# A change to a kernel

A Trainium2 kernel in raw Bass for eight cores. Each change is traced through the code before it is run; then its result is given, and at the end why.

## The inputs

From the reference program:

~~~python
D_MODEL = 1024
BATCH = 8
SEQ = 2048
DEPTH = 1
DEC_BATCH = 128
DEC_SEQ = 1
PAST_LEN = 16384
D_A = D_MODEL // 2
G_A = 4
GC_A = D_A // G_A
WINDOWS = (2, 4, 8, 16)
POOL_BUF = max(WINDOWS) - 1
D_B = D_MODEL // 2
G_B = 4
C_B = D_B // G_B
CHUNK = 128
D_IN = 2 * D_A + 3 * D_B + 2 * D_MODEL
EPS = 1e-6
def setup_inputs(seed: int = 0) -> dict:
    key = jax.random.key(seed)
    ks = jax.random.split(key, 24)
    f = jnp.float32
    nrm = lambda k, s, sc: jax.random.normal(k, s, f) * sc
    return {
        "x_prompt": nrm(ks[0], (BATCH, SEQ, D_MODEL), 1.0),
        "x_sample": nrm(ks[1], (DEC_BATCH, DEC_SEQ, D_MODEL), 1.0),
        "state_pool": nrm(ks[2], (DEPTH, DEC_BATCH, POOL_BUF, D_A), 0.6),
        "c_prompt": nrm(ks[3], (BATCH, D_MODEL), 1.0),
        "c_sample": nrm(ks[4], (DEC_BATCH, D_MODEL), 1.0),
        "w_ada": nrm(ks[5], (DEPTH, D_MODEL, 3 * D_MODEL), 0.5 * D_MODEL ** -0.5),
        "b_ada": nrm(ks[6], (DEPTH, 3 * D_MODEL), 0.02),
        "norm_gain": 1.0 + nrm(ks[7], (DEPTH, D_MODEL), 0.05),
        "w_in": nrm(ks[8], (DEPTH, D_MODEL, D_IN), D_MODEL ** -0.5),
        "pool_w": nrm(ks[9], (DEPTH, G_A, GC_A, GC_A), GC_A ** -0.5),
        "pool_b": nrm(ks[10], (DEPTH, G_A, GC_A), 0.02),
        "pool_scale": 1.0 + nrm(ks[11], (DEPTH, D_A), 0.1),
        "sgu_ln_g": 1.0 + nrm(ks[12], (DEPTH, D_B), 0.05),
        "sgu_ln_b": nrm(ks[13], (DEPTH, D_B), 0.02),
        "sgu_w": nrm(ks[14], (DEPTH, G_B, CHUNK, CHUNK), CHUNK ** -0.5),
        "sgu_b": 1.0 + nrm(ks[15], (DEPTH, G_B, CHUNK), 0.1),
        "w_branch_a": nrm(ks[16], (DEPTH, D_A, D_MODEL), D_A ** -0.5),
        "w_branch_b": nrm(ks[17], (DEPTH, D_B, D_MODEL), D_B ** -0.5),
        "w_out": nrm(ks[18], (DEPTH, D_MODEL, D_MODEL), D_MODEL ** -0.5),
        "final_gain": 1.0 + nrm(ks[19], (D_MODEL,), 0.05),
    }
~~~

## The kernel

This version passes the check below. Parts that the changes do not touch are left out, as marked.

~~~python
import numpy as np
import concourse.bass as bass
import concourse.mybir as mybir
from concourse.bass_utils import run_bass_kernel_spmd
F32, BF16 = mybir.dt.float32, mybir.dt.bfloat16
AF = mybir.ActivationFunctionType
ALU = mybir.AluOpType
D = 1024
T = 2048
NS = 16
DA = 512
DIN = 4608
PBUF = 15
EPS = 1e-6
WINDOWS = (2, 4, 8, 16)
C_A, C_GA, C_U, C_V, C_GB, C_MA, C_MB = 0, 512, 1024, 1536, 2048, 2560, 3584
NCOL = NS + T
PIECES = ((0, 414), (414, 828), (828, 1240), (1240, 1652), (1652, 2064))
PCOL = 414
SAMPLE = 16
K_SHIFT, K_SCALE, K_NG, K_PB, K_PSC, K_LNG, K_LNB, K_W00, K_INVC, K_ALL = 0, 8, 16, 24, 28, 32, 36, 40, 44, 108
NC_MOD, NC_GATE = 17, 33
SBUF_BASE = 16512
SBUF_LIMIT = 229344
O_HT = SBUF_BASE
O_XHI = O_HT + 8 * NCOL * 2
O_C = O_XHI + 8 * D * 4
O_UG = O_C + 8 * NCOL * 2
O_SGA = O_UG + 4 * NCOL * 2
O_RING = O_SGA + 4 * NCOL * 2
N_SLOT, SLOT = 7, 8192
O_CONST = O_RING + N_SLOT * SLOT
TEMP = 14464
O_TEMP = SBUF_LIMIT - TEMP
WEIGHTS = ("scale0", "scale1", "shift0", "shift1", "a", "v", "u", "gb", "ga",
           "ma0", "mb0", "bab0", "ma1", "mb1", "bab1", "gate0", "gate1", "out0", "out1")
class Count:
    def __init__(self):
        self.total, self.place = {}, {}
    def up(self, sem, key, by=1):
        self.total[sem] = self.total.get(sem, 0) + by
        self.place[sem, key] = self.total[sem]
        return by
    def at(self, sem, key):
        return self.place.get((sem, key), 1)
class Waits:
    def __init__(self, engine):
        self.engine, self.passed = engine, {}
    def wait_ge(self, sem, value):
        if self.passed.get(sem.name, 0) < value:
            self.engine.wait_ge(sem, value)
            self.passed[sem.name] = value
# ... lines 53 to 61 left out
    for half in range(2):
# ... lines 63 to 68 left out
def emit(count):
    nc = bass.Bass("TRN2", target_bir_lowering=False)
    def din(name, shape, dt=F32):
        return nc.dram_tensor(name, list(shape), dt, kind="ExternalInput").ap()
    def dout(name, shape, dt=F32):
        return nc.dram_tensor(name, list(shape), dt, kind="ExternalOutput").ap()
# ... lines 75 to 77 left out
    cT_l = din("cT_l", [128, 8 * NC_GATE])
# ... lines 79 to 92 left out
    k_ident = din("k_ident", [128, 128])
# ... lines 94 to 101 left out
    def sb(name, shape, dt, at):
        return nc.alloc_sbuf_tensor_at(name, list(shape), dt, offset=at)
    hT = sb("hT", [128, 8, NCOL], BF16, O_HT)
    ug = sb("ug", [128, 4, NCOL], BF16, O_UG)
    sga = sb("sga", [128, 4, NCOL], BF16, O_SGA)
    vn = sb("vn", [128, 16, 512], BF16, O_C)
    apool = sb("apool", [128, 4, NCOL], BF16, O_C + 16384)
    mergedT = sb("mergedT", [128, 8, NCOL], BF16, O_C)
    x_in = ([sb(f"xin{t}", [128, D], F32, O_UG + t * 4096) for t in range(4)]
            + [sb(f"xin{t}", [128, D], F32, O_SGA + (t - 4) * 4096) for t in range(4, 8)]
            + [sb(f"xhi{t}", [128, D], F32, O_XHI + (t - 8) * 4096) for t in range(8, 16)]
            + [sb("xins", [NS, D], F32, O_C + 8192)])
    x_out = ([sb(f"xlo{t}", [128, D], F32, O_HT + t * 4096) for t in range(8)] + x_in[8:16]
             + [sb("xouts", [NS, D], F32, O_SGA + 8192)])
    slot_of = {}
    for n, name in enumerate(WEIGHTS):
        at_ = O_RING + (n % N_SLOT) * SLOT
        if name.startswith("bab"):
            slot_of[name] = sb("w_" + name, [128, 2, 4, 512], BF16, at_)
        elif name[:-1] in ("scale", "shift"):
            slot_of[name] = sb("w_" + name, [128, 4, D], BF16, at_)
        else:
            slot_of[name] = sb("w_" + name, [128, 8, 512], BF16, at_)
    off = [O_CONST]
    def const(name, shape, dt):
        n = {F32: 4, BF16: 2}[dt]
        for d_ in shape[1:]:
            n *= d_
        here = off[0]
        off[0] += (n + 31) // 32 * 32
        assert off[0] <= O_TEMP, (name, off[0] - O_TEMP)
        return sb(name, shape, dt, here)
    ident_f = const("ident_f", [128, 128], F32)
# ... lines 135 to 139 left out
    small = const("small", [128, K_ALL], F32)
    pb2 = const("pb2", [128, 4], F32)
    s1 = const("s1", [128, 8, NC_MOD], F32)
    shift = const("shift", [128, 8, NC_MOD], F32)
    cT = const("cT", [128, 8, NC_GATE], BF16)
    aT = const("aT", [128, 4, 32], F32)
    psumT = const("psumT", [128, 4, NS], F32)
    negh = const("negh", [128, 1], F32)
# ... lines 148 to 150 left out
    xn = [sb(f"xn{i}", [128, D], BF16, (O_TEMP if i < 4 else O_UG) + i % 4 * 2048) for i in range(8)]
    xn_s = sb("xns", [NS, D], BF16, O_C + 12288)
    vg = [sb(f"vg{i}", [128, 512], F32, O_TEMP + 8192 + i * 2048) for i in range(3)]
    cT_f = sb("cTf", [128, 8, NC_GATE], F32, O_TEMP + 8192)
    h_mid = sb("hmid", [128, 8, NS], F32, O_TEMP + 8192 + 2048)
# ... lines 156 to 169 left out
    W_PT = 1040
# ... lines 171 to 180 left out
    banks = [nc.alloc_psum_tensor(f"pbk{i}", [128, 512], F32) for i in range(8)]
    S = {}
    def s(name):
        if name not in S:
            S[name] = nc.alloc_semaphore(name)
        return S[name]
    up, at = count.up, count.at
    w_ada_v = w_ada.rearrange("(k p) n -> p k n", p=128)
# ... lines 189 to 192 left out
    w_from = {"scale0": w_ada_v[:, 0:4, D:2 * D], "scale1": w_ada_v[:, 4:8, D:2 * D],
              "shift0": w_ada_v[:, 0:4, 0:D], "shift1": w_ada_v[:, 4:8, 0:D],
# ... lines 195 to 198 left out
        w_from[name] = w_in_v[:, :, col:col + 512]
    w_last = {"scale0": ("mod", "scale"), "scale1": ("mod", "scale"), "shift0": ("mod", "shift"), "shift1": ("mod", "shift"),
              "a": ("a", 3, 4), "v": ("v", SAMPLE), "u": ("u", 3, 4), "gb": ("gb", 3, 4), "ga": ("ga", 3, 4),
# ... lines 202 to 206 left out
    order = [("const", "first"), ("c",)]
    order += [("W", n) for n in ("scale0", "scale1", "shift0", "shift1", "a", "v")]
    for t in (0, 1, 2, 3, SAMPLE):
        order += [("X", t), ("root", t, t + 1), ("xn", t)]
    order += [("T", 0), ("T", "s"), ("mod", "scale"), ("mod", "shift"), ("E", 0), ("E", "s"), ("a", 0)]
    for b in range(4):
        if b == 3:
            order += [("a", 3), ("a", 4), ("const", "rest")]
        for i in range(4):
            t = 4 * b + i
            if b == 0:
                order += [("X", t + 4), ("root", t + 4, t + 5), ("xn", t + 4)]
                order += [("T", 1), ("E", 1)] if i == 3 else []
            order += [("v", t)]
            if b < 2 and i > 0:
                order += [("X", t + 7)]
            if t > 0:
                order += [("vn", t - 1)]
        if b < 2:
            n = 4 * b + 8
            order += [("X", n + 3), ("root", n, n + 4)] + [("xn", t) for t in range(n, n + 4)]
            order += [("a", b + 1), ("T", b + 2), ("E", b + 2)]
# ... lines 229 to 235 left out
    def next_step(wanted):
        return [steps.pop(0)] if wanted and steps else []
# ... lines 238 to 254 left out
    for half in range(2):
# ... lines 256 to 267 left out
    rows = {t: 128 for t in range(16)} | {SAMPLE: NS}
# ... lines 269 to 272 left out
    bank_of = {}
    def columns(t):
        return slice(0, NS) if t == SAMPLE else slice(NS + t * 128, NS + (t + 1) * 128)
    def last_block(p):
        return (PIECES[p][1] - 1 - NS) // 512
    def x_rows(t):
        return xs if t == SAMPLE else xp[t * 128:(t + 1) * 128, :]
    def pe_program(e):
# ... lines 281 to 283 left out
        def bank(key, sem, by):
            j = n_bank[0] % 8
            n_bank[0] += 1
            if held[j]:
                pe.wait_ge(s(held[j][0]), at(*held[j]))
            held[j], bank_of[key] = (sem, by), banks[j]
            return banks[j]
        def wait_weights(name):
            if name == "v":
                pe.wait_ge(s("d_v_low"), 16)
            pe.wait_ge(s("d_" + name), at("d_" + name, 1))
        def wait_h(b):
            for q in range(b + 1):
                pe.wait_ge(s("hD"), at("hD", (q, 5)))
                pe.wait_ge(s("hA"), at("hA", (q, 7)))
        def feature_major(key, name, j, p, sem, by):
            bk, (c0, c1), w = bank(key, sem, by), PIECES[p], slot_of[name]
            wait_weights(name)
            for k in range(8):
                ins = e.matmul(bk[:, 0:c1 - c0], w[:, k, j * 128:(j + 1) * 128], hT[:, k, c0:c1], start=k == 0, stop=k == 7)
            ins.then_inc(s("bank"), up("bank", key))
        for stage, *at_ in order:
            if stage == "T" and at_[0] == "s":
                bk = bank(("T", "s"), "hS", 0)
                pe.wait_ge(s("ident_b"), at("ident_b", 0))
                pe.wait_ge(s("xn"), at("xn", SAMPLE))
                o = bk[:, :].bitcast(BF16)
                for k in range(8):
                    ins = e.transpose(o[:, k * NS:(k + 1) * NS], xn_s[:, k * 128:(k + 1) * 128], ident_b[0:NS, 0:NS])
                ins.then_inc(s("xT"), up("xT", SAMPLE))
            elif stage == "T":
                b = at_[0]
                views = []
                for q in range(4):
                    bk = bank(("T", b, q), "hD" if q < 3 else "hA", (b, (1, 3, 5, 7)[q]))
                    views.append(bk[:, :].bitcast(BF16))
                pe.wait_ge(s("ident_b"), at("ident_b", 0))
                for i in range(4):
                    t = 4 * b + i
                    pe.wait_ge(s("xn"), at("xn", t))
                    for k in range(8):
                        c0 = (k % 2) * 512 + i * 128
                        ins = e.transpose(views[k // 2][:, c0:c0 + 128], xn[x_order.index(t) % 8][:, k * 128:(k + 1) * 128], ident_b[:, :])
                    ins.then_inc(s("xT"), up("xT", t))
            elif stage == "mod":
                which = at_[0]
                bk = bank(("mod", which), "s1" if which == "scale" else "shift", 0)
                pe.wait_ge(s("silu_c"), at("silu_c", 0))
                wait_weights(which + "0")
                wait_weights(which + "1")
                for n in range(8):
                    for k in range(8):
                        ins = e.matmul(bk[:, n * NC_MOD:(n + 1) * NC_MOD], slot_of[f"{which}{k // 4}"][:, k % 4, n * 128:(n + 1) * 128],
                                       cT[:, k, 0:NC_MOD], start=k == 0, stop=k == 7)
                ins.then_inc(s("bank"), up("bank", ("mod", which)))
            elif stage == "a":
                p = at_[0]
                wait_h(last_block(p))
                pe.wait_ge(s("hS"), at("hS", 0))
                for g in range(4):
                    feature_major(("a", g, p), "a", g, p, "a", (g, p))
            elif stage == "v":
                t = at_[0]
                P = rows[t]
# ... lines 348 to 350 left out
                bk = bank(("v", t), "vg", t)
# ... lines 352 to 354 left out
            elif stage == "tail":
# ... lines 356 to 368 left out
                pe.wait_ge(s("a"), at("a", (3, 4)))
# ... lines 370 to 451 left out
    def act_program(e):
        act = Waits(e)
        def full(key):
            act.wait_ge(s("bank"), at("bank", key))
            return bank_of[key]
        for t in (1, 3):
            e.dma_start(out=x_in[t][:, :], in_=x_rows(t)).then_inc(s(f"d_x{t}"), up(f"d_x{t}", 0, 16))
        for stage, *at_ in order:
# ... lines 460 to 462 left out
            elif stage == "X":
                t = at_[0]
                P = rows[t]
# ... lines 466 to 473 left out
                else:
                    out = xn_s
                e.activation(out[0:P, :], x_in[t][0:P, :], AF.Square, scale=D ** -0.5, accum_out=ss[0:P, t:t + 1]).then_inc(s("xx"), up("xx", t))
            elif stage == "E" and at_[0] != "s":
                b = at_[0]
                act.wait_ge(s("s1"), at("s1", 0))
                act.wait_ge(s("shift"), at("shift", 0))
                act.wait_ge(s("xT"), at("xT", 4 * b + 3))
                for k in (4, 6, 7):
                    view = bank_of["T", b, k // 2][:, :].bitcast(BF16)
                    e.activation(hT[:, k, NS + b * 512:NS + (b + 1) * 512], view[:, (k % 2) * 512:(k % 2 + 1) * 512], AF.Identity,
                                 bias=shift[:, k, 16:17], scale=s1[:, k, 16:17]).then_inc(s("hA"), up("hA", (b, k)))
            elif stage == "a":
                p = at_[0]
                c0, c1 = PIECES[p]
                for g in range(4):
                    bk = full(("a", g, p))
                    if p == 0:
                        e.activation(aT[:, g, 0:16], bk[:, 0:NS], AF.Copy)
                        e.activation(apool[:, g, NS:c1], bk[:, NS:c1], AF.Copy).then_inc(s("a"), up("a", (g, p)))
                    else:
                        if p == 4:
                            e.activation(aT[:, g, 16:32], bk[:, c1 - c0 - 16:c1 - c0], AF.Copy)
                        e.activation(apool[:, g, c0:c1], bk[:, 0:c1 - c0], AF.Copy).then_inc(s("a"), up("a", (g, p)))
# ... lines 498 to 540 left out
            elif stage == "out" and at_[0] != "rows":
                t = at_[0]
                P = rows[t]
# ... lines 544 to 547 left out
    def dve_program(e):
        dve = Waits(e)
        def full(key):
            dve.wait_ge(s("bank"), at("bank", key))
            return bank_of[key]
        def add(out, x, y):
            return e.scalar_tensor_tensor(out, x, 1.0, y, ALU.mult, ALU.add)
        def pool_step(g, half, i):
            w, L = WINDOWS[g], NS + half * 1024
            base = L - (w - (2 << (i - 1))) if i else 0
            if i:
                dve.wait_ge(s("p_step"), at("p_step", (g, half, i - 1)))
            if i <= g:
                far = 1 << i
                c0, dst = L - (w - 2 * far), pt[i % 2]
                if i == 0:
                    if (g, half) != pool_order[0]:
                        before = pool_order[pool_order.index((g, half)) - 1]
                        dve.wait_ge(s("pooled"), at("pooled", before))
                    new, old = apool[:, g, c0:L + 1024], apool[:, g, c0 - 1:L + 1023]
                else:
                    src = pt[(i - 1) % 2]
                    new, old = src[:, c0 - base:L + 1024 - base], src[:, c0 - far - base:L + 1024 - far - base]
                add(dst[:, 0:L + 1024 - c0], new, old).then_inc(s("p_step"), up("p_step", (g, half, i)))
                return
            src = pt[g % 2]
            if half == 0:
                e.tensor_tensor(src[:, 0:16], src[:, 0:16], small[:, K_INVC + g * 16:K_INVC + (g + 1) * 16], ALU.mult).then_inc(
                    s("p_first"), up("p_first", g))
                dve.wait_ge(s("p_first"), at("p_first", g))
            ins = e.scalar_tensor_tensor(apool[:, g, L:L + 1024], apool[:, g, L:L + 1024], -float(w), src[:, 0:1024], ALU.mult, ALU.add)
            if half == 0:
                dve.wait_ge(s("psum"), at("psum", 0))
                ins = e.scalar_tensor_tensor(apool[:, g, 0:NS], aT[:, g, 0:NS], 1.0 - w, psumT[:, g, :], ALU.mult, ALU.add)
            ins.then_inc(s("pooled"), up("pooled", (g, half)))
        for stage, *at_ in order:
# ... lines 584 to 587 left out
            elif stage == "xn":
                t = at_[0]
                P = rows[t]
                dve.wait_ge(s("rr"), at("rr", t))
                out = xn_s if t == SAMPLE else xn[x_order.index(t) % 8]
                e.tensor_scalar(out[0:P, :], x_in[t][0:P, :], rr[0:P, t:t + 1], None, ALU.mult).then_inc(s("xn"), up("xn", t))
            elif stage == "mod":
                bk = full(("mod", at_[0]))
                view = bk[:, 0:8 * NC_MOD].rearrange("p (k c) -> p k c", c=NC_MOD)
                dve.wait_ge(s("d_small"), 16)
                if at_[0] == "scale":
                    e.tensor_tensor(s1[:, :, :], view, small[:, K_SCALE:K_SCALE + 8].rearrange("p (k o) -> p k o", o=1).to_broadcast(
                        [128, 8, NC_MOD]), ALU.add).then_inc(s("scale"), up("scale", 0))
                    dve.wait_ge(s("scale"), at("scale", 0))
                    e.scalar_tensor_tensor(s1[:, :, :], s1[:, :, :], 1.0, small[:, K_NG:K_NG + 8].rearrange("p (k o) -> p k o", o=1).to_broadcast(
                        [128, 8, NC_MOD]), ALU.add, ALU.mult).then_inc(s("s1"), up("s1", 0))
                else:
                    e.tensor_tensor(shift[:, :, :], view, small[:, K_SHIFT:K_SHIFT + 8].rearrange("p (k o) -> p k o", o=1).to_broadcast(
                        [128, 8, NC_MOD]), ALU.add).then_inc(s("shift"), up("shift", 0))
            elif stage == "E" and at_[0] == "s":
                dve.wait_ge(s("xT"), at("xT", SAMPLE))
                view = bank_of["T", "s"][:, :].bitcast(BF16)[:, 0:8 * NS].rearrange("p (k c) -> p k c", c=NS)
                e.tensor_tensor(h_mid[:, :, :], view, s1[:, :, 0:NS], ALU.mult).then_inc(s("h_mid"), up("h_mid", 0))
                dve.wait_ge(s("h_mid"), at("h_mid", 0))
                e.tensor_tensor(hT[:, :, 0:NS], h_mid[:, :, :], shift[:, :, 0:NS], ALU.add).then_inc(s("hS"), up("hS", 0))
            elif stage == "E":
                b = at_[0]
                dve.wait_ge(s("s1"), at("s1", 0))
                dve.wait_ge(s("shift"), at("shift", 0))
                dve.wait_ge(s("xT"), at("xT", 4 * b + 3))
                for k in (0, 1, 2, 3, 5):
                    if k == 5:
                        dve.wait_ge(s("hA"), at("hA", (b, 4)))
                    view = bank_of["T", b, k // 2][:, :].bitcast(BF16)
                    e.tensor_scalar(hT[:, k, NS + b * 512:NS + (b + 1) * 512], view[:, (k % 2) * 512:(k % 2 + 1) * 512],
                                    s1[:, k, 16:17], shift[:, k, 16:17], ALU.mult, ALU.add).then_inc(s("hD"), up("hD", (b, k)))
# ... lines 624 to 647 left out
            elif stage == "vn":
# ... lines 649 to 653 left out
                out = vn_s[:, :] if t == SAMPLE else vn[:, t, :]
                e.tensor_scalar(out, g_, mean, inv, ALU.subtract, ALU.mult).then_inc(s("vn"), up("vn", t))
                if t >= 15:
                    dve.wait_ge(s("d_ln"), 32)
# ... lines 658 to 692 left out
            elif stage == "pool":
                g, half, i = at_
                dve.wait_ge(s("a"), at("a", (g, 4)))
# ... lines 696 to 750 left out
            elif stage == "fin":
                t = at_[0]
                P = rows[t]
# ... lines 754 to 757 left out
    def pool_program(e):
        pool = Waits(e)
        def root(inv, mean, P, sem, keys):
            e.tensor_scalar(inv, mean, EPS, 1.0, ALU.add, ALU.mult).then_inc(s("eps"), up("eps", (sem, keys[-1])))
            pool.wait_ge(s("eps"), at("eps", (sem, keys[-1])))
            ins = e.tensor_tensor(inv, inv, negh[0:P, :].to_broadcast([P, len(keys)]), ALU.pow)
            ins.then_inc(s(sem), up(sem, keys[-1]))
            for key in keys[:-1]:
                count.place[sem, key] = count.place[sem, keys[-1]]
        for stage, *at_ in order:
            if stage == "W":
                name = at_[0]
                n = WEIGHTS.index(name)
                if n >= N_SLOT:
                    before = WEIGHTS[n - N_SLOT]
                    pool.wait_ge(s("bank"), at("bank", w_last[before]))
                if name.startswith("bab"):
                    c0 = 512 * int(name[3])
                    e.dma_start(out=slot_of[name][:, 0, :, :], in_=w_ba_v[:, :, c0:c0 + 512]).then_inc(s("d_" + name), up("d_" + name, 0, 16))
                    e.dma_start(out=slot_of[name][:, 1, :, :], in_=w_bb_v[:, :, c0:c0 + 512]).then_inc(s("d_" + name), up("d_" + name, 1, 16))
                elif name == "v":
                    e.dma_start(out=slot_of[name][:, 0:4, :], in_=w_from[name][:, 0:4, :]).then_inc(s("d_v_low"), up("d_v_low", 1, 16))
                    e.dma_start(out=slot_of[name][:, 4:8, :], in_=w_from[name][:, 4:8, :]).then_inc(s("d_v"), up("d_v", 1, 16))
                    e.memset(negh[:, :], -0.5).then_inc(s("negh"), up("negh", 0))
                    pool.wait_ge(s("negh"), at("negh", 0))
                else:
                    e.dma_start(out=slot_of[name][:, :, :], in_=w_from[name]).then_inc(s("d_" + name), up("d_" + name, 1, 16))
            elif stage == "root":
                t0, t1 = at_
                pool.wait_ge(s("xx"), at("xx", t1 - 1))
                root(rr[0:rows[t0], t0:t1], ss[0:rows[t0], t0:t1], rows[t0], "rr", list(range(t0, t1)))
            elif stage == "v":
# ... lines 790 to 813 left out
    def sp_program(e):
        sp = Waits(e)
        e.dma_start(out=cT_f[:, :, :], in_=cT_l.rearrange("p (k c) -> p k c", c=NC_GATE)).then_inc(s("d_c"), up("d_c", 0, 16))
        e.dma_start(out=ident_f[:, :], in_=k_ident).then_inc(s("d_ident"), up("d_ident", 0, 16))
        for stage, *at_ in order:
            if stage == "X":
                t = at_[0]
                if t == 4:
                    sp.wait_ge(s("d_v_low"), 16)
                if t not in (1, 3):
                    e.dma_start(out=x_in[t][0:rows[t], :], in_=x_rows(t)).then_inc(s(f"d_x{t}"), up(f"d_x{t}", 0, 16))
                if t == SAMPLE:
                    e.dma_start(out=small[:, :], in_=small_l).then_inc(s("d_small"), up("d_small", 0, 16))
            elif stage == "const" and at_[0] == "load":
                sp.wait_ge(s("xn"), at("xn", 3))
# ... lines 829 to 883 left out
def build():
    count = Count()
    emit(count)
    count.total = {}
    return emit(count)
# ... lines 889 to 895 left out
    small = np.concatenate([
        b_ada[0].T, b_ada[1].T, f(inp["norm_gain"]).reshape(8, 128).T, f(inp["pool_b"])[0].T,
        f(inp["pool_scale"]).reshape(4, 128).T, f(inp["sgu_ln_g"]).reshape(4, 128).T, f(inp["sgu_ln_b"]).reshape(4, 128).T,
        np.broadcast_to(sgu_w[:, 0, 0], (128, 4)), np.broadcast_to(invcw, (128, 64))], axis=1)
# ... lines 900 to 929 left out
_NC = None
def kernel(**inputs):
    global _NC
    if _NC is None:
        _NC = build()
# ... lines 935 to 945 left out
~~~

## The check

Each version is built for the chip and then run in the instruction-level simulator with its race detector on. The run must end, and the outputs must be finite and agree with the reference within bounds. A version can fail by a data race, a semaphore race, a deadlock, NaN or inf, wrong values, a read of memory that it has not written, or a refusal by the build. The simulator fills memory that was never written with NaN and refuses most reads of bytes that still belong to an earlier tile.

## Change 1, to the kernel above

~~~diff
--- before.py
+++ after.py
@@ -32,7 +32,7 @@
 O_CONST = O_RING + N_SLOT * SLOT
 TEMP = 14464
 O_TEMP = SBUF_LIMIT - TEMP
-WEIGHTS = ("scale0", "scale1", "shift0", "shift1", "a", "v", "u", "gb", "ga",
+WEIGHTS = ("scale0", "scale1", "a", "shift0", "shift1", "v", "u", "gb", "ga",
            "ma0", "mb0", "bab0", "ma1", "mb1", "bab1", "gate0", "gate1", "out0", "out1")
 class Count:
     def __init__(self):
@@ -110,7 +110,7 @@
     x_in = ([sb(f"xin{t}", [128, D], F32, O_UG + t * 4096) for t in range(4)]
             + [sb(f"xin{t}", [128, D], F32, O_SGA + (t - 4) * 4096) for t in range(4, 8)]
             + [sb(f"xhi{t}", [128, D], F32, O_XHI + (t - 8) * 4096) for t in range(8, 16)]
-            + [sb("xins", [NS, D], F32, O_C + 8192)])
+            + [sb("xins", [NS, D], F32, O_TEMP + 8192)])
     x_out = ([sb(f"xlo{t}", [128, D], F32, O_HT + t * 4096) for t in range(8)] + x_in[8:16]
              + [sb("xouts", [NS, D], F32, O_SGA + 8192)])
     slot_of = {}
@@ -118,8 +118,6 @@
         at_ = O_RING + (n % N_SLOT) * SLOT
         if name.startswith("bab"):
             slot_of[name] = sb("w_" + name, [128, 2, 4, 512], BF16, at_)
-        elif name[:-1] in ("scale", "shift"):
-            slot_of[name] = sb("w_" + name, [128, 4, D], BF16, at_)
         else:
             slot_of[name] = sb("w_" + name, [128, 8, 512], BF16, at_)
     off = [O_CONST]
@@ -139,20 +137,24 @@
     Dg = const("Dg", [NS, 4, NS], BF16)
     small = const("small", [128, K_ALL], F32)
     pb2 = const("pb2", [128, 4], F32)
+    hs17 = const("hs17", [128, 8, NC_MOD], BF16)
     s1 = const("s1", [128, 8, NC_MOD], F32)
     shift = const("shift", [128, 8, NC_MOD], F32)
     cT = const("cT", [128, 8, NC_GATE], BF16)
     aT = const("aT", [128, 4, 32], F32)
+    beta = const("beta", [128, 4], F32)
     psumT = const("psumT", [128, 4, NS], F32)
     negh = const("negh", [128, 1], F32)
     ss, rr, rstd, ss2, r2 = [const(n, [128, 17], F32) for n in ("ss", "rr", "rstd", "ss2", "r2")]
     mv = const("mv", [128, 17, 2], F32)
     st6 = [const(f"st6{i}", [128, 6], F32) for i in range(3)]
     xn = [sb(f"xn{i}", [128, D], BF16, (O_TEMP if i < 4 else O_UG) + i % 4 * 2048) for i in range(8)]
-    xn_s = sb("xns", [NS, D], BF16, O_C + 12288)
+    xn_s = sb("xns", [NS, D], BF16, O_RING + 5 * SLOT)
+    wa_f = sb("wa_f", [128, 8, 512], F32, O_C)
+    wa_s = sb("wa_s", [128, 8, 512], BF16, O_RING + 6 * SLOT)
     vg = [sb(f"vg{i}", [128, 512], F32, O_TEMP + 8192 + i * 2048) for i in range(3)]
-    cT_f = sb("cTf", [128, 8, NC_GATE], F32, O_TEMP + 8192)
-    h_mid = sb("hmid", [128, 8, NS], F32, O_TEMP + 8192 + 2048)
+    cT_f = sb("cTf", [128, 8, NC_GATE], F32, O_TEMP + 12288)
+    h_mid = sb("hmid", [128, 8, NS], F32, O_TEMP + 13344)
     stg_pw = sb("stg_pw", [128, 512], F32, O_UG + 8192)
     stg_psc = sb("stg_psc", [128, 512], F32, O_UG + 10240)
     stg_sw = sb("stg_sw", [128, 4, 128], F32, O_UG + 12288)
@@ -190,42 +192,39 @@
     w_out_v = w_out.rearrange("(k p) n -> p k n", p=128)
     w_ba_v = w_ba.rearrange("(k p) n -> p k n", p=128)
     w_bb_v = w_bb.rearrange("(k p) n -> p k n", p=128)
-    w_from = {"scale0": w_ada_v[:, 0:4, D:2 * D], "scale1": w_ada_v[:, 4:8, D:2 * D],
-              "shift0": w_ada_v[:, 0:4, 0:D], "shift1": w_ada_v[:, 4:8, 0:D],
+    w_from = {"scale0": w_ada_v[:, :, D:D + 512], "scale1": w_ada_v[:, :, D + 512:2 * D],
+              "shift0": w_ada_v[:, :, 0:512], "shift1": w_ada_v[:, :, 512:D],
               "gate0": w_ada_v[:, :, 2 * D:2 * D + 512], "gate1": w_ada_v[:, :, 2 * D + 512:3 * D],
               "out0": w_out_v[:, :, 0:512], "out1": w_out_v[:, :, 512:D]}
     for name, col in (("a", C_A), ("v", C_V), ("u", C_U), ("gb", C_GB), ("ga", C_GA), ("ma0", C_MA), ("ma1", C_MA + 512),
                       ("mb0", C_MB), ("mb1", C_MB + 512)):
         w_from[name] = w_in_v[:, :, col:col + 512]
-    w_last = {"scale0": ("mod", "scale"), "scale1": ("mod", "scale"), "shift0": ("mod", "shift"), "shift1": ("mod", "shift"),
-              "a": ("a", 3, 4), "v": ("v", SAMPLE), "u": ("u", 3, 4), "gb": ("gb", 3, 4), "ga": ("ga", 3, 4),
+    w_last = {"scale0": ("mod", "scale", 0), "scale1": ("mod", "scale", 1), "shift0": ("mod", "shift", 0),
+              "shift1": ("mod", "shift", 1), "a": ("a", 3, 3), "v": ("v", SAMPLE), "u": ("u", 3, 4), "gb": ("gb", 3, 4), "ga": ("ga", 3, 4),
               "ma0": ("ma", 3, 4), "mb0": ("mb", 3, 4), "bab0": ("bb", 3, 4), "ma1": ("ma", 7, 4), "mb1": ("mb", 7, 4)}
     between = {(7, 0): [("gate", "rows")], (4, 1): [("gate", "spread"), ("gated w", "load", 0)], (6, 1): [("out", "rows")],
                (4, 2): [("gated w", 0)], (5, 2): [("gated w", 1)], (6, 2): [("gated w", 2)],
                (7, 2): [("gated w", 3), ("gated w", "load", 1)], (6, 3): [("gated w", 4)], (7, 3): [("gated w", 5)],
                (4, 4): [("gated w", 6)], (5, 4): [("gated w", 7)]}
-    order = [("const", "first"), ("c",)]
-    order += [("W", n) for n in ("scale0", "scale1", "shift0", "shift1", "a", "v")]
+    order = [("const", "first"), ("c",), ("W", "scale0"), ("W", "scale1"), ("const", "negh")]
     for t in (0, 1, 2, 3, SAMPLE):
         order += [("X", t), ("root", t, t + 1), ("xn", t)]
-    order += [("T", 0), ("T", "s"), ("mod", "scale"), ("mod", "shift"), ("E", 0), ("E", "s"), ("a", 0)]
+    order += [("T", 0), ("T", "s"), ("E", 0), ("mod", "scale", 0), ("wa", 0), ("mod", "scale", 1), ("wa", 1)]
+    for b in range(4):
+        if b < 3:
+            n = 4 * b + 4
+            order += [("X", n), ("X", n + 1), ("root", n, n + 2), ("xn", n), ("xn", n + 1), ("a", 0, b), ("X", n + 2), ("a", 1, b),
+                      ("X", n + 3), ("root", n + 2, n + 4), ("xn", n + 2), ("xn", n + 3), ("a", 2, b)]
+            order += [("a", 3, 0), ("T", 1), ("E", 1), ("wa", "s")] if b == 0 else [("T", b + 1), ("E", b + 1), ("a", 3, b)]
+            order += [("W", "shift0"), ("W", "shift1"), ("W", "v")] if b == 1 else []
+        else:
+            order += [("a", g, b) for g in range(4)]
+    order += [("mod", "shift", 0), ("mod", "shift", 1), ("R", 0), ("E", "s"), ("R", 1), ("a", "s"), ("R", 2), ("R", 3)]
     for b in range(4):
         if b == 3:
-            order += [("a", 3), ("a", 4), ("const", "rest")]
-        for i in range(4):
-            t = 4 * b + i
-            if b == 0:
-                order += [("X", t + 4), ("root", t + 4, t + 5), ("xn", t + 4)]
-                order += [("T", 1), ("E", 1)] if i == 3 else []
-            order += [("v", t)]
-            if b < 2 and i > 0:
-                order += [("X", t + 7)]
-            if t > 0:
-                order += [("vn", t - 1)]
-        if b < 2:
-            n = 4 * b + 8
-            order += [("X", n + 3), ("root", n, n + 4)] + [("xn", t) for t in range(n, n + 4)]
-            order += [("a", b + 1), ("T", b + 2), ("E", b + 2)]
+            order += [("const", "rest")]
+        for t in range(4 * b, 4 * b + 4):
+            order += [("v", t)] + ([("vn", t - 1)] if t > 0 else [])
         if b == 0:
             order += [("const", "load")]
         order += [("W", ("u", "gb", "ga", "ma0")[b])]
@@ -294,8 +293,8 @@
             pe.wait_ge(s("d_" + name), at("d_" + name, 1))
         def wait_h(b):
             for q in range(b + 1):
-                pe.wait_ge(s("hD"), at("hD", (q, 5)))
-                pe.wait_ge(s("hA"), at("hA", (q, 7)))
+                pe.wait_ge(s("rD"), at("rD", (q, 5)))
+                pe.wait_ge(s("rA"), at("rA", (q, 7)))
         def feature_major(key, name, j, p, sem, by):
             bk, (c0, c1), w = bank(key, sem, by), PIECES[p], slot_of[name]
             wait_weights(name)
@@ -315,8 +314,7 @@
                 b = at_[0]
                 views = []
                 for q in range(4):
-                    bk = bank(("T", b, q), "hD" if q < 3 else "hA", (b, (1, 3, 5, 7)[q]))
-                    views.append(bk[:, :].bitcast(BF16))
+                    views.append(bank(("T", b, q), "xh", (b, q))[:, :].bitcast(BF16))
                 pe.wait_ge(s("ident_b"), at("ident_b", 0))
                 for i in range(4):
                     t = 4 * b + i
@@ -326,28 +324,41 @@
                         ins = e.transpose(views[k // 2][:, c0:c0 + 128], xn[x_order.index(t) % 8][:, k * 128:(k + 1) * 128], ident_b[:, :])
                     ins.then_inc(s("xT"), up("xT", t))
             elif stage == "mod":
-                which = at_[0]
-                bk = bank(("mod", which), "s1" if which == "scale" else "shift", 0)
+                which, half = at_
+                bk = bank(("mod", which, half), "s1" if which == "scale" else "shift", half)
                 pe.wait_ge(s("silu_c"), at("silu_c", 0))
-                wait_weights(which + "0")
-                wait_weights(which + "1")
-                for n in range(8):
+                wait_weights(f"{which}{half}")
+                for n in range(4):
                     for k in range(8):
-                        ins = e.matmul(bk[:, n * NC_MOD:(n + 1) * NC_MOD], slot_of[f"{which}{k // 4}"][:, k % 4, n * 128:(n + 1) * 128],
+                        ins = e.matmul(bk[:, n * NC_MOD:(n + 1) * NC_MOD], slot_of[f"{which}{half}"][:, k, n * 128:(n + 1) * 128],
                                        cT[:, k, 0:NC_MOD], start=k == 0, stop=k == 7)
-                ins.then_inc(s("bank"), up("bank", ("mod", which)))
+                ins.then_inc(s("bank"), up("bank", ("mod", which, half)))
+            elif stage == "a" and at_[0] == "s":
+                bk = bank(("a", "s"), "aT", 0)
+                pe.wait_ge(s("wa_s"), at("wa_s", 1))
+                pe.wait_ge(s("hs17"), at("hs17", 1))
+                for g in range(4):
+                    for k in range(8):
+                        ins = e.matmul(bk[:, g * NC_MOD:(g + 1) * NC_MOD], wa_s[:, k, g * 128:(g + 1) * 128], hs17[:, k, :],
+                                       start=k == 0, stop=k == 7)
+                ins.then_inc(s("bank"), up("bank", ("a", "s")))
             elif stage == "a":
-                p = at_[0]
-                wait_h(last_block(p))
-                pe.wait_ge(s("hS"), at("hS", 0))
-                for g in range(4):
-                    feature_major(("a", g, p), "a", g, p, "a", (g, p))
+                g, b = at_
+                bk = bank(("a", g, b), "a", (g, b))
+                for k in range(8):
+                    pe.wait_ge(s("xh"), at("xh", (b, k // 2)))
+                    pe.wait_ge(s("waD" if k % 2 == 0 else "waA"), at("waD" if k % 2 == 0 else "waA", k))
+                    ins = e.matmul(bk[:, :], slot_of["a"][:, k, g * 128:(g + 1) * 128], hT[:, k, NS + b * 512:NS + (b + 1) * 512],
+                                   start=k == 0, stop=k == 7)
+                ins.then_inc(s("bank"), up("bank", ("a", g, b)))
             elif stage == "v":
                 t = at_[0]
                 P = rows[t]
                 wait_weights("v")
                 if t < SAMPLE:
                     wait_h(t // 4)
+                else:
+                    pe.wait_ge(s("hS"), at("hS", 0))
                 bk = bank(("v", t), "vg", t)
                 for k in range(8):
                     ins = e.matmul(bk[0:P, :], hT[:, k, columns(t)], slot_of["v"][:, k, :], start=k == 0, stop=k == 7)
@@ -366,7 +377,7 @@
                                        sel_sb[:, (h * 4 + g) * NS:(h * 4 + g + 1) * NS], start=h == 0, stop=h == 1)
                 ins.then_inc(s("bank"), up("bank", "prefix"))
                 bk = bank("aT", "a_rows", 0)
-                pe.wait_ge(s("a"), at("a", (3, 4)))
+                pe.wait_ge(s("aT"), at("aT", 0))
                 for g in range(4):
                     ins = e.transpose(bk[0:32, g * 128:(g + 1) * 128], aT[:, g, :], ident_f[:, :])
                 ins.then_inc(s("bank"), up("bank", "aT"))
@@ -454,8 +465,6 @@
         def full(key):
             act.wait_ge(s("bank"), at("bank", key))
             return bank_of[key]
-        for t in (1, 3):
-            e.dma_start(out=x_in[t][:, :], in_=x_rows(t)).then_inc(s(f"d_x{t}"), up(f"d_x{t}", 0, 16))
         for stage, *at_ in order:
             if stage == "c":
                 act.wait_ge(s("d_c"), 16)
@@ -474,27 +483,26 @@
                 else:
                     out = xn_s
                 e.activation(out[0:P, :], x_in[t][0:P, :], AF.Square, scale=D ** -0.5, accum_out=ss[0:P, t:t + 1]).then_inc(s("xx"), up("xx", t))
-            elif stage == "E" and at_[0] != "s":
+            elif stage == "wa" and at_[0] != "s":
+                half = at_[0]
+                act.wait_ge(s(f"d_wa{half}"), 16)
+                act.wait_ge(s("s1"), at("s1", half))
+                for k in (4 * half + 1, 4 * half + 3):
+                    e.activation(slot_of["a"][:, k, :], wa_f[:, k, :], AF.Copy, scale=s1[:, k, 16:17]).then_inc(s("waA"), up("waA", k))
+            elif stage == "R":
                 b = at_[0]
-                act.wait_ge(s("s1"), at("s1", 0))
-                act.wait_ge(s("shift"), at("shift", 0))
-                act.wait_ge(s("xT"), at("xT", 4 * b + 3))
-                for k in (4, 6, 7):
-                    view = bank_of["T", b, k // 2][:, :].bitcast(BF16)
-                    e.activation(hT[:, k, NS + b * 512:NS + (b + 1) * 512], view[:, (k % 2) * 512:(k % 2 + 1) * 512], AF.Identity,
-                                 bias=shift[:, k, 16:17], scale=s1[:, k, 16:17]).then_inc(s("hA"), up("hA", (b, k)))
-            elif stage == "a":
-                p = at_[0]
-                c0, c1 = PIECES[p]
-                for g in range(4):
-                    bk = full(("a", g, p))
-                    if p == 0:
-                        e.activation(aT[:, g, 0:16], bk[:, 0:NS], AF.Copy)
-                        e.activation(apool[:, g, NS:c1], bk[:, NS:c1], AF.Copy).then_inc(s("a"), up("a", (g, p)))
-                    else:
-                        if p == 4:
-                            e.activation(aT[:, g, 16:32], bk[:, c1 - c0 - 16:c1 - c0], AF.Copy)
-                        e.activation(apool[:, g, c0:c1], bk[:, 0:c1 - c0], AF.Copy).then_inc(s("a"), up("a", (g, p)))
+                here = slice(NS + b * 512, NS + (b + 1) * 512)
+                act.wait_ge(s("bank"), at("bank", ("a", 3, b)))
+                for k in (3, 6, 7):
+                    act.wait_ge(s("shift"), at("shift", k // 4))
+                    e.activation(hT[:, k, here], hT[:, k, here], AF.Identity, bias=shift[:, k, 16:17], scale=s1[:, k, 16:17]).then_inc(
+                        s("rA"), up("rA", (b, k)))
+            elif stage == "a" and at_[0] != "s":
+                g, b = at_
+                bk = full(("a", g, b))
+                if b == 3:
+                    e.activation(aT[:, g, 16:32], bk[:, 496:512], AF.Copy)
+                e.activation(apool[:, g, NS + b * 512:NS + (b + 1) * 512], bk[:, :], AF.Copy).then_inc(s("a"), up("a", (g, b)))
             elif stage == "v":
                 t = at_[0]
                 P, n = rows[t], v_order.index(t)
@@ -578,6 +586,7 @@
             ins = e.scalar_tensor_tensor(apool[:, g, L:L + 1024], apool[:, g, L:L + 1024], -float(w), src[:, 0:1024], ALU.mult, ALU.add)
             if half == 0:
                 dve.wait_ge(s("psum"), at("psum", 0))
+                dve.wait_ge(s("aT"), at("aT", 0))
                 ins = e.scalar_tensor_tensor(apool[:, g, 0:NS], aT[:, g, 0:NS], 1.0 - w, psumT[:, g, :], ALU.mult, ALU.add)
             ins.then_inc(s("pooled"), up("pooled", (g, half)))
         for stage, *at_ in order:
@@ -592,35 +601,58 @@
                 out = xn_s if t == SAMPLE else xn[x_order.index(t) % 8]
                 e.tensor_scalar(out[0:P, :], x_in[t][0:P, :], rr[0:P, t:t + 1], None, ALU.mult).then_inc(s("xn"), up("xn", t))
             elif stage == "mod":
-                bk = full(("mod", at_[0]))
-                view = bk[:, 0:8 * NC_MOD].rearrange("p (k c) -> p k c", c=NC_MOD)
+                which, half = at_
+                bk = full(("mod", which, half))
+                ks = slice(4 * half, 4 * half + 4)
+                view = bk[:, 0:4 * NC_MOD].rearrange("p (k c) -> p k c", c=NC_MOD)
+                bias = (K_SCALE if which == "scale" else K_SHIFT) + 4 * half
+                wide = lambda c: small[:, c:c + 4].rearrange("p (k o) -> p k o", o=1).to_broadcast([128, 4, NC_MOD])
                 dve.wait_ge(s("d_small"), 16)
-                if at_[0] == "scale":
-                    e.tensor_tensor(s1[:, :, :], view, small[:, K_SCALE:K_SCALE + 8].rearrange("p (k o) -> p k o", o=1).to_broadcast(
-                        [128, 8, NC_MOD]), ALU.add).then_inc(s("scale"), up("scale", 0))
-                    dve.wait_ge(s("scale"), at("scale", 0))
-                    e.scalar_tensor_tensor(s1[:, :, :], s1[:, :, :], 1.0, small[:, K_NG:K_NG + 8].rearrange("p (k o) -> p k o", o=1).to_broadcast(
-                        [128, 8, NC_MOD]), ALU.add, ALU.mult).then_inc(s("s1"), up("s1", 0))
+                if which == "scale":
+                    e.tensor_tensor(s1[:, ks, :], view, wide(bias), ALU.add).then_inc(s("scale"), up("scale", half))
+                    dve.wait_ge(s("scale"), at("scale", half))
+                    e.scalar_tensor_tensor(s1[:, ks, :], s1[:, ks, :], 1.0, wide(K_NG + 4 * half), ALU.add, ALU.mult).then_inc(
+                        s("s1"), up("s1", half))
                 else:
-                    e.tensor_tensor(shift[:, :, :], view, small[:, K_SHIFT:K_SHIFT + 8].rearrange("p (k o) -> p k o", o=1).to_broadcast(
-                        [128, 8, NC_MOD]), ALU.add).then_inc(s("shift"), up("shift", 0))
+                    e.tensor_tensor(shift[:, ks, :], view, wide(bias), ALU.add).then_inc(s("shift"), up("shift", half))
+            elif stage == "wa" and at_[0] != "s":
+                half = at_[0]
+                dve.wait_ge(s(f"d_wa{half}"), 16)
+                dve.wait_ge(s("s1"), at("s1", half))
+                for k in (4 * half, 4 * half + 2):
+                    e.tensor_scalar(slot_of["a"][:, k, :], wa_f[:, k, :], s1[:, k, 16:17], None, ALU.mult).then_inc(s("waD"), up("waD", k))
             elif stage == "E" and at_[0] == "s":
                 dve.wait_ge(s("xT"), at("xT", SAMPLE))
+                dve.wait_ge(s("shift"), at("shift", 1))
                 view = bank_of["T", "s"][:, :].bitcast(BF16)[:, 0:8 * NS].rearrange("p (k c) -> p k c", c=NS)
                 e.tensor_tensor(h_mid[:, :, :], view, s1[:, :, 0:NS], ALU.mult).then_inc(s("h_mid"), up("h_mid", 0))
+                e.tensor_copy(hs17[:, :, NS:NC_MOD], shift[:, :, NS:NC_MOD]).then_inc(s("hs17"), up("hs17", 0))
                 dve.wait_ge(s("h_mid"), at("h_mid", 0))
+                e.tensor_tensor(hs17[:, :, 0:NS], h_mid[:, :, :], shift[:, :, 0:NS], ALU.add).then_inc(s("hs17"), up("hs17", 1))
                 e.tensor_tensor(hT[:, :, 0:NS], h_mid[:, :, :], shift[:, :, 0:NS], ALU.add).then_inc(s("hS"), up("hS", 0))
             elif stage == "E":
                 b = at_[0]
-                dve.wait_ge(s("s1"), at("s1", 0))
-                dve.wait_ge(s("shift"), at("shift", 0))
                 dve.wait_ge(s("xT"), at("xT", 4 * b + 3))
-                for k in (0, 1, 2, 3, 5):
-                    if k == 5:
-                        dve.wait_ge(s("hA"), at("hA", (b, 4)))
-                    view = bank_of["T", b, k // 2][:, :].bitcast(BF16)
-                    e.tensor_scalar(hT[:, k, NS + b * 512:NS + (b + 1) * 512], view[:, (k % 2) * 512:(k % 2 + 1) * 512],
-                                    s1[:, k, 16:17], shift[:, k, 16:17], ALU.mult, ALU.add).then_inc(s("hD"), up("hD", (b, k)))
+                for q in range(4):
+                    view = bank_of["T", b, q][:, :].bitcast(BF16).rearrange("p (k c) -> p k c", c=512)
+                    e.tensor_copy(hT[:, 2 * q:2 * q + 2, NS + b * 512:NS + (b + 1) * 512], view).then_inc(s("xh"), up("xh", (b, q)))
+            elif stage == "R":
+                b = at_[0]
+                here = slice(NS + b * 512, NS + (b + 1) * 512)
+                dve.wait_ge(s("bank"), at("bank", ("a", 3, b)))
+                for k in (0, 1, 2, 4, 5):
+                    dve.wait_ge(s("shift"), at("shift", k // 4))
+                    e.tensor_scalar(hT[:, k, here], hT[:, k, here], s1[:, k, 16:17], shift[:, k, 16:17], ALU.mult, ALU.add).then_inc(
+                        s("rD"), up("rD", (b, k)))
+            elif stage == "a" and at_[0] == "s":
+                bk = full(("a", "s"))
+                view = bk[:, 0:4 * NC_MOD].rearrange("p (g c) -> p g c", c=NC_MOD)
+                dve.wait_ge(s("a"), at("a", (3, 3)))
+                e.tensor_copy(aT[:, :, 0:NS], view[:, :, 0:NS])
+                e.tensor_copy(beta[:, :], view[:, :, NS]).then_inc(s("beta"), up("beta", 0))
+                dve.wait_ge(s("beta"), at("beta", 0))
+                e.tensor_tensor(aT[:, :, 16:32], aT[:, :, 16:32], beta[:, :].rearrange("p (g o) -> p g o", o=1).to_broadcast([128, 4, 16]),
+                                ALU.add).then_inc(s("aT"), up("aT", 0))
             elif stage == "const" and at_[0] == "rest":
                 dve.wait_ge(s("d_sw"), 32)
                 e.tensor_tensor(stg_sw[:, :, :], stg_sw[:, :, :], stg_tril[:, :, :].to_broadcast([128, 4, 128]), ALU.mult).then_inc(
@@ -651,6 +683,9 @@
                 g_, mean, inv = vg[n % 3][0:P, :], mv[0:P, t, 0:1], rstd[0:P, t:t + 1]
                 dve.wait_ge(s("mv"), at("mv", t))
                 dve.wait_ge(s("rstd"), at("rstd", t))
+                if t == 0:
+                    dve.wait_ge(s("waA"), at("waA", 7))
+                    dve.wait_ge(s("wa_s"), at("wa_s", 1))
                 out = vn_s[:, :] if t == SAMPLE else vn[:, t, :]
                 e.tensor_scalar(out, g_, mean, inv, ALU.subtract, ALU.mult).then_inc(s("vn"), up("vn", t))
                 if t >= 15:
@@ -692,7 +727,7 @@
                                        ALU.mult, ALU.mult).then_inc(s("us"), up("us", (g, b)))
             elif stage == "pool":
                 g, half, i = at_
-                dve.wait_ge(s("a"), at("a", (g, 4)))
+                dve.wait_ge(s("a"), at("a", (g, 3)))
                 dve.wait_ge(s("d_nv"), 32)
                 pool_step(g, half, i)
             elif stage == "ga":
@@ -768,7 +803,11 @@
             if stage == "W":
                 name = at_[0]
                 n = WEIGHTS.index(name)
-                if n >= N_SLOT:
+                if name == "v":
+                    pool.wait_ge(s("xT"), at("xT", SAMPLE))
+                elif name == "u":
+                    pool.wait_ge(s("bank"), at("bank", ("a", "s")))
+                elif n >= N_SLOT:
                     before = WEIGHTS[n - N_SLOT]
                     pool.wait_ge(s("bank"), at("bank", w_last[before]))
                 if name.startswith("bab"):
@@ -778,10 +817,16 @@
                 elif name == "v":
                     e.dma_start(out=slot_of[name][:, 0:4, :], in_=w_from[name][:, 0:4, :]).then_inc(s("d_v_low"), up("d_v_low", 1, 16))
                     e.dma_start(out=slot_of[name][:, 4:8, :], in_=w_from[name][:, 4:8, :]).then_inc(s("d_v"), up("d_v", 1, 16))
-                    e.memset(negh[:, :], -0.5).then_inc(s("negh"), up("negh", 0))
-                    pool.wait_ge(s("negh"), at("negh", 0))
                 else:
                     e.dma_start(out=slot_of[name][:, :, :], in_=w_from[name]).then_inc(s("d_" + name), up("d_" + name, 1, 16))
+            elif stage == "const" and at_[0] == "negh":
+                e.memset(negh[:, :], -0.5).then_inc(s("negh"), up("negh", 0))
+                pool.wait_ge(s("negh"), at("negh", 0))
+            elif stage == "wa" and at_[0] == "s":
+                for half in range(2):
+                    pool.wait_ge(s(f"d_wa{half}"), 16)
+                    ks = slice(4 * half, 4 * half + 4)
+                    e.tensor_copy(wa_s[:, ks, :], wa_f[:, ks, :]).then_inc(s("wa_s"), up("wa_s", half))
             elif stage == "root":
                 t0, t1 = at_
                 pool.wait_ge(s("xx"), at("xx", t1 - 1))
@@ -813,18 +858,21 @@
                 root(r2[0:rows[t], t:t + 1], ss2[0:rows[t], t:t + 1], rows[t], "r2", [t])
     def sp_program(e):
         sp = Waits(e)
-        e.dma_start(out=cT_f[:, :, :], in_=cT_l.rearrange("p (k c) -> p k c", c=NC_GATE)).then_inc(s("d_c"), up("d_c", 0, 16))
-        e.dma_start(out=ident_f[:, :], in_=k_ident).then_inc(s("d_ident"), up("d_ident", 0, 16))
         for stage, *at_ in order:
             if stage == "X":
                 t = at_[0]
-                if t == 4:
-                    sp.wait_ge(s("d_v_low"), 16)
-                if t not in (1, 3):
-                    e.dma_start(out=x_in[t][0:rows[t], :], in_=x_rows(t)).then_inc(s(f"d_x{t}"), up(f"d_x{t}", 0, 16))
-                if t == SAMPLE:
+                e.dma_start(out=x_in[t][0:rows[t], :], in_=x_rows(t)).then_inc(s(f"d_x{t}"), up(f"d_x{t}", 0, 16))
+                if t == 0:
+                    e.dma_start(out=ident_f[:, :], in_=k_ident).then_inc(s("d_ident"), up("d_ident", 0, 16))
+                elif t == 1:
+                    e.dma_start(out=cT_f[:, :, :], in_=cT_l.rearrange("p (k c) -> p k c", c=NC_GATE)).then_inc(s("d_c"), up("d_c", 0, 16))
+                elif t == SAMPLE:
                     e.dma_start(out=small[:, :], in_=small_l).then_inc(s("d_small"), up("d_small", 0, 16))
+                    for half in range(2):
+                        ks = slice(4 * half, 4 * half + 4)
+                        e.dma_start(out=wa_f[:, ks, :], in_=w_from["a"][:, ks, :]).then_inc(s(f"d_wa{half}"), up(f"d_wa{half}", 0, 16))
             elif stage == "const" and at_[0] == "load":
+                sp.wait_ge(s("d_v"), at("d_v", 1))
                 sp.wait_ge(s("xn"), at("xn", 3))
                 e.dma_start(out=stg_sw[:, :, :], in_=swt_l.rearrange("p (g t) -> p g t", t=128)).then_inc(s("d_sw"), up("d_sw", 0, 16))
                 e.dma_start(out=stg_tril[:, :, :], in_=k_tril.rearrange("p (o t) -> p o t", o=1)).then_inc(s("d_sw"), up("d_sw", 1, 16))
~~~

### Trace

1. The hunks, in order.
 - `WEIGHTS`: "a" moves to ring slot 2, shift0 and shift1 to slots 3 and 4; "v" stays in slot 5 and "u" in slot 6.
 - `xins` moves to O_TEMP+8192; all scale and shift slots become [128,8,512].
 - New: `hs17`, `beta`, `wa_f` at O_C, `wa_s` at ring slot 6. Moved: `xn_s` to ring slot 5, `cT_f`, `h_mid`.
 - `w_from`, `w_last` and `order` are rewritten: ("W","a") goes, `wa`, `R` and ("a","s") come, and ("E","s") moves late.
 - PE: `wait_h` takes rD/rA; the T banks are released by `xh`; mod comes in halves; `a` is per (g, b); ("a","s") is new.
 - ACT: `wa`, `R`, `a`. DVE: mod, `wa`, `E`, `R`, ("a","s"), one more wait in `pool_step`, two in `vn`.
 - Pool: waits for v and u, `negh`, the `wa_s` copy. SP: new load order, the `wa_f` loads, a `d_v` wait.

2. Addresses. hT is 33024 bytes from 16512, so O_XHI=49536, O_C=82304, O_UG=115328, O_SGA=131840, O_RING=148352, O_CONST=205696, O_TEMP=214880. `wa_f` is 8*512*4=16384 bytes and covers exactly `vn`; `apool` starts at O_C+16384, so it is clear of it. `xins` takes TEMP+8192..12288, `cT_f` 1056 bytes to 13344, `h_mid` 512 bytes to 13856, inside 14464. The constants grow by 288+32=320 bytes; four constants are left out, so the total against 9184 cannot be formed.

3. Who writes slot "a" now? DVE writes k=0,2,4,6 and ACT k=1,3,5,7 from `wa_f` in stage `wa`, and PE waits `waD` or `waA` at each k before its matmul. `wa_f` is loaded by SP under `d_wa0` and `d_wa1`, and both engines wait 16. The half of `s1` used is waited for. The slot has its writer before its reader.

4. Do `xn_s` and `wa_s` collide with the ring? "v" is loaded only after `pool.wait_ge(s("xT"), at("xT", SAMPLE))`, which follows the transposes that read `xn_s`. "u" waits for the bank of ("a","s"), the last reader of `wa_s`. Both close.

5. New operands. `tensor_copy(hT[...], view)` reads bf16 from PSUM on DVE, which the Trainium skill allows at element-aligned addresses. The Pool copies touch only SBUF. The `a` output is [128,512] fp32, one full bank. These are legal.

6. The PE bank rotation in the new order needs a run by hand, because `bank` makes PE wait on the previous holder: `if held[j]: pe.wait_ge(s(held[j][0]), at(*held[j]))`. Calls are numbered from the first T; a nonzero start would only rotate the names.
 - ("T",0): calls 0–3, banks 0–3, held by xh (0,0)..(0,3).
 - ("T","s"): call 4, bank 4, held by ("hS",0), from the unchanged line `bk = bank(("T", "s"), "hS", 0)`.
 - ("mod","scale",0): call 5, bank 5. ("mod","scale",1): call 6, bank 6.
 - ("a",0,0): call 7, bank 7. ("a",1,0): call 8, bank 0, waits xh (0,0). ("a",2,0): call 9, bank 1. ("a",3,0): call 10, bank 2.
 - ("T",1): call 11, bank 3, waits xh (0,3)=4; call 12, bank 4, waits hS at 1.

7. Is hS raised before ("T",1) can need it? Its only printed increment is DVE's ("E","s"): `e.tensor_tensor(hT[:, :, 0:NS], h_mid...).then_inc(s("hS"), up("hS", 0))`. In the new order ("E","s") stands after the whole b loop, after both shift mods and ("R",0). DVE walks the same `order` list in sequence, and ("E",1) comes before it.

8. Could DVE get past ("E",1)? That stage begins with `dve.wait_ge(s("xT"), at("xT", 4 * b + 3))`, with b=1 key 7. The xT increment for tile 7 is PE's, in ("T",1), after all four of its `bank` calls. PE stands in the second of them. So PE waits for hS from DVE, and DVE waits for xT from PE.

9. Could another path raise hS, or could the wait be dropped? `Waits.wait_ge` skips a wait only when `passed` already holds 1 for hS. PE's printed hS wait in stage v now sits only in the SAMPLE branch, later in the order. `at("hS", 0)` is 1 in the second emit, and the default is also 1. Even apart from the DVE queue, ("E","s") waits `shift` at half 1, which needs PE's ("mod","shift",1), placed after ("T",1) on PE. So there is a second cycle through the same wait. No omitted stage falls between ("T","s") and ("T",1) in PE's list, since every entry there that PE handles is printed.

10. Why did the old order not stop here? There ("E","s") came before ("a",0) in `order`; call 12 was ("v",1), and DVE could reach hS with no PE stage beyond the two mods. The move of ("E","s") behind the shift mods, with the bank hold left on hS, is the difference.

11. Does anything fail earlier? Before ("T",1) PE needs ident_b, xn 0–3 and SAMPLE, silu_c and the scale weights. scale0 and scale1 are issued at the start. `cT_f`, `small` and `wa_f` are loaded by SP at X 1 and X SAMPLE. `negh` is written before the first `root`. x tiles 1 and 3 now load from SP, which drops its t not in (1, 3) test. Part of ACT's X branch, which guards the scratch in xn 4–7 over x_in[0] and x_in[1], is left out and is not judged.

12. Later suspicions, briefly. `h_mid` lies inside vg[2] (TEMP+12288..14336). The hS op reads it after the hs17 increment, while PE's ("v",2) waits rD and rA for block 0 and, from ("a","s"), hs17. The bank-4 wait on hS, if it were ever met, would order that read, so it is no separate fault. `vn` at t=0 writes over `wa_f` and waits waA 7 and wa_s 1, with ("a",3,0), whose bank DVE waits for in ("R",0), downstream of waD. `aT` columns 0..16 are read in `pool_step` after the aT wait. None of these is reached before step 8.

13. Weighing. The circular wait of steps 6 to 9 holds on every schedule: PE at the second bank of ("T",1) needs hS≥1, and DVE can raise hS only after xT for tile 7 and after the shift mods, both behind that PE wait. No earlier fault follows from the printed lines; the unseen ACT scratch waits leave a small chance of an earlier race. The forecast is a deadlock in block 1's transposes.

Verdict before the run: it deadlocks (chance of passing: 3 in 100).

### Result

The version deadlocked.

~~~text
DeadlockException: Deadlock detected!
simulate(): machine quiescent with 5 timeline(s) still parked — deadlock:
  Core 0: PE waits for DVE, DVE waits for PE.
  Core 0: PE is stuck at I-327 (EventSemaphore, just after kernel.py:351): hS (Sem110) is 0 and must be >= 1. DVE I-3615 (TensorTensor, kernel.py:632) would add 1, but comes 42 instructions after I-3573, where DVE is stuck.
  Core 0: DVE is stuck at I-3573 (EventSemaphore, just before kernel.py:638): xT (Sem102) is 5 and must be >= 9. PE I-338 (Matmult, kernel.py:324) would add 1, but comes 11 instructions after I-327, where PE is stuck; 11 more instructions would add to it.
  Core 0: SP is stuck at I-4788 (EventSemaphore, just before kernel.py:877): d_v (Sem118) is 0 and must be >= 16. PL I-4453 (DMACopy, kernel.py:819) would add 16, but comes 8 instructions after I-4445, where PL is stuck.
  Core 0: ACT is stuck at I-3031 (EventSemaphore, just before kernel.py:505): bank (Sem105) is 6 and must be >= 7. PE I-378 (Matmult, kernel.py:351) would add 1, but comes 51 instructions after I-327, where PE is stuck; 329 more instructions would add to it.
  Core 0: PL is stuck at I-4445 (EventSemaphore, just before kernel.py:796): xx (Sem165) is 11 and must be >= 13. ACT I-3035 (Activation, kernel.py:485) would add 1, but comes 4 instructions after I-3031, where ACT is stuck; 5 more instructions would add to it.
~~~

## Trying a fix

Steps 6 to 9 found it: PE's I-327 is the bank-4 wait for hS>=1, and DVE's I-3573 waits xT>=9, still 5. A repair can empty the sample bank before ("T",1); copying it into h_mid does so. As a guard, PE's ("a","s") then also waits for hS, since the bank hold no longer orders h_mid's last read before vg[2] is written.

~~~diff
--- before.py
+++ after.py
@@ -304,5 +304,5 @@
         for stage, *at_ in order:
             if stage == "T" and at_[0] == "s":
-                bk = bank(("T", "s"), "hS", 0)
+                bk = bank(("T", "s"), "h_mid", "x")
                 pe.wait_ge(s("ident_b"), at("ident_b", 0))
                 pe.wait_ge(s("xn"), at("xn", SAMPLE))
@@ -338,4 +338,5 @@
                 pe.wait_ge(s("wa_s"), at("wa_s", 1))
                 pe.wait_ge(s("hs17"), at("hs17", 1))
+                pe.wait_ge(s("hS"), at("hS", 0))
                 for g in range(4):
                     for k in range(8):
@@ -622,9 +623,12 @@
                 for k in (4 * half, 4 * half + 2):
                     e.tensor_scalar(slot_of["a"][:, k, :], wa_f[:, k, :], s1[:, k, 16:17], None, ALU.mult).then_inc(s("waD"), up("waD", k))
+            elif stage == "T" and at_[0] == "s":
+                dve.wait_ge(s("xT"), at("xT", SAMPLE))
+                view = bank_of["T", "s"][:, :].bitcast(BF16)[:, 0:8 * NS].rearrange("p (k c) -> p k c", c=NS)
+                e.tensor_copy(h_mid[:, :, :], view).then_inc(s("h_mid"), up("h_mid", "x"))
             elif stage == "E" and at_[0] == "s":
-                dve.wait_ge(s("xT"), at("xT", SAMPLE))
+                dve.wait_ge(s("h_mid"), at("h_mid", "x"))
                 dve.wait_ge(s("shift"), at("shift", 1))
-                view = bank_of["T", "s"][:, :].bitcast(BF16)[:, 0:8 * NS].rearrange("p (k c) -> p k c", c=NS)
-                e.tensor_tensor(h_mid[:, :, :], view, s1[:, :, 0:NS], ALU.mult).then_inc(s("h_mid"), up("h_mid", 0))
+                e.tensor_tensor(h_mid[:, :, :], h_mid[:, :, :], s1[:, :, 0:NS], ALU.mult).then_inc(s("h_mid"), up("h_mid", 0))
                 e.tensor_copy(hs17[:, :, NS:NC_MOD], shift[:, :, NS:NC_MOD]).then_inc(s("hs17"), up("hs17", 0))
                 dve.wait_ge(s("h_mid"), at("h_mid", 0))
~~~

DVE's copy needs only xT 5, so bank 4 is free before ("T",1). The h_mid count becomes 1, then 2, with no new semaphore or space. Recounting the rotation through ("a","s") finds no other backward hold, and ("E","s") needs only the two shift mods from PE. The added hS wait orders h_mid against vg[2]. The main risk is a fault in left-out lines, such as a scratch race or a stale hD wait, that the deadlock hid. Chance of passing: 72 in 100.

The patched version passed the check.

The run confirms that the deadlock is gone and that no later fault stops the simulator; the patched version was not run on a chip. The patch cures the fault. It costs one DVE copy ahead of ("E",0), and ("a","s") now waits for `hS`; no run tested that wait alone. Raising `hS` before hs17's second count would give the same order. "needs only the two shift mods from PE" is too narrow: ("E","s") also reads `s1`, from the scale mods, and the transposed rows.

## Why change 1 failed

The rule comes from the code: since `bank` makes PE wait on a bank's previous holder, the release of a bank must not depend on work queued behind the bank's next use. Before the change, the sample bank's next use was ("v",1), with ("E","s") and both mods ahead of it in `order`, so the hold on `hS` was harmless. Two engines waiting on each other's semaphores would hang a chip too; the Trainium skill's page on debugging hangs lists unsatisfiable semaphore waits first (chip not run).

The trace in hindsight. Steps 6 to 8 decided it, and step 9's second path through the shift mods also stands. One sentence is false: step 10 ends by naming the move of ("E","s") behind the shift mods as the difference, but it stood behind ("mod","shift") in the old order too. The difference is that it and the shift mods now stand behind ("T",1) and ("E",1).

For a repair that frees bank 4 without `hS` and leaves `h_mid` and the order of the two counts as they are, the hs17 count does not settle step 12's `h_mid` doubt: it rises before the last read of `h_mid`. The patched version orders that read before the vg[2] write by PE's wait for `hS` in ("a","s"). Step 11 left open the left-out ACT lines; the simulator found no race in them when it ran the patched version to the end.

To carry over. When a change moves the stage that releases a PSUM bank, run the bank rotation by hand to its next use and check two things: that the releasing stage stands earlier in the other engine's queue than anything needing that use, and that the releasing stage itself waits for nothing that the first engine does only after that use.
